# A change to a kernel

A Trainium2 kernel in Tile. Each change is traced through the code before it is run; then its result is given, and at the end why.

## The inputs

From the reference program:

~~~python
D_MODEL = 1024
BATCH = 1
SEQ = 1024
DEPTH = 1
N_META = 16
MLA_HEADS = 8
Q_LORA = 768
KV_LORA = 256
QK_NOPE = 128
QK_ROPE = 64
V_HEAD = 128
ROPE_THETA = 10000.0
Q_BLOCK = 128
NEG_INF = -1e30
SSD_INNER = 2 * D_MODEL
SSD_HEAD_DIM = 64
SSD_HEADS = SSD_INNER // SSD_HEAD_DIM
SSD_GROUPS = 4
SSD_HEADS_PER_GROUP = SSD_HEADS // SSD_GROUPS
SSD_STATE = 128
SSD_CONV = 4
SSD_CONV_DIM = SSD_INNER + 2 * SSD_GROUPS * SSD_STATE
CHUNK = 128
DT_MIN = 0.001
DT_MAX = 0.1
D_FF = 2816
FFN_CONV = 3
LN_EPS = 1e-5
RMS_EPS = 1e-6
DEEPNORM_ALPHA = (2 * DEPTH) ** 0.25
DEEPNORM_BETA = (8 * DEPTH) ** -0.25
IN_SIZES = (Q_LORA, KV_LORA, QK_ROPE, SSD_INNER, SSD_CONV_DIM, SSD_HEADS, D_MODEL, D_MODEL)
IN_COLS = sum(IN_SIZES)
kernel_name = "hybrid_mla_ssd_gated_deepnorm"
_first_inputs = setup_inputs
_narrow_inputs = setup_inputs
~~~

The reference program's inputs, by name, type and shape:

~~~text
x: float32 [1, 1024, 1024]
meta_tokens: float32 [16, 1024]
emb_ln_g: float32 [1024]
emb_ln_b: float32 [1024]
w_in: float32 [1, 1024, 8288]
q_norm_g: float32 [1, 768]
w_q_b: float32 [1, 768, 1536]
kv_norm_g: float32 [1, 256]
w_kv_b: float32 [1, 256, 2048]
w_o_attn: float32 [1, 1024, 1024]
ssd_conv_w: float32 [1, 4, 3072]
ssd_conv_b: float32 [1, 3072]
dt_bias: float32 [1, 32]
a_log: float32 [1, 32]
d_skip: float32 [1, 32]
ssd_norm_g: float32 [1, 2048]
w_o_ssd: float32 [1, 2048, 1024]
w_out: float32 [1, 1024, 1024]
ln1_g: float32 [1, 1024]
ln1_b: float32 [1, 1024]
w_up: float32 [1, 1024, 5632]
ffn_conv_w: float32 [1, 3, 5632]
ffn_conv_b: float32 [1, 5632]
w_down: float32 [1, 2816, 1024]
ln2_g: float32 [1, 1024]
ln2_b: float32 [1, 1024]
~~~

## The kernel

This version passes the check below. Parts that the changes do not touch are left out, as marked.

~~~python
from contextlib import ExitStack
import numpy as np
import concourse.bass as bass
import concourse.tile as tile
from concourse import mybir
from concourse._compat import with_exitstack
F32 = mybir.dt.float32
F32R = mybir.dt.float32r
I32 = mybir.dt.int32
AF = mybir.ActivationFunctionType
ALU = mybir.AluOpType
AX = mybir.AxisListType
P = 128
D = 1024
NMETA = 16
SEQ = 1024
T = NMETA + SEQ
KT = D // P
Q_LORA, KV_LORA, ROPE = 768, 256, 64
HEADS = 8
SSD_INNER, GROUPS, STATE, SHEADS = 2048, 4, 128, 32
DFF = 2816
NFF = DFF // P
LN_EPS, RMS_EPS = 1e-5, 1e-6
ALPHA = 2.0 ** 0.25
SCALE = (128 + 64) ** -0.5
NEG = -1e30
C0 = (0, 348, 696)
C1 = (348, 696, 1040)
E0 = (0, 344, 692)
NEED = 14
OUT0 = NMETA
S = 116
NSC = 9
QT = []
for _c, _sizes in ((0, (111, 111, 112)), (1, (116, 116, 116)), (2, (115, 115, 114))):
    _t = max(C0[_c], NEED)
    for _m in _sizes:
        QT.append((_c, _t, _m))
        _t += _m
    assert _t == C1[_c]
O_Q, O_KV, O_PE = 0, 768, 1024
O_Z = 1088
O_X = O_Z + SSD_INNER
O_B = O_X + SSD_INNER
O_C = O_B + GROUPS * STATE
O_DT = O_C + GROUPS * STATE
O_GA = O_DT + SHEADS
O_GS = O_GA + D
B_Q, B_KV, B_DT = 0, 6, 8
B_B, B_C, B_X, B_Z, B_GA, B_GS = 9, 13, 17, 33, 49, 57
N_WIN = 65
_VC = {}
_n = 0
for _name, _w in (("emb_g", 8), ("emb_b", 8), ("q_g", 6), ("kv_g", 2), ("cw", 96), ("cb", 24),
                  ("sg", 16), ("dsk", 16), ("ln1_g", 8), ("ln1_b", 8), ("fw", 132), ("fb", 44),
                  ("dtb", 1), ("alog", 1)):
    _VC[_name] = _n
    _n += _w
NVC = _n
_CC = {}
_n = 0
for _name, _w in (("ident", 128), ("smask", 116), ("sel", 32), ("rot", 128), ("dup", 128), ("duprot", 128),
                  ("amask", 116)):
    _CC[_name] = _n
    _n += _w
NCC = _n
NCC1 = _CC["rot"]
FF_PARTS = ((0, 2), (2, 6), (6, 10), (10, 14), (14, 18), (18, 22))
G_ATT = 3
MAGIC = float(0x5F3759DF)
LOG1P = [1.0 / (2 * k + 1) for k in range(9)]
@with_exitstack
def tile_hybrid(ctx: ExitStack, tc: tile.TileContext, x, vecs, consts, cos, sin, win, wqb, wk, wv,
                woa, wos, wout, wup, wdn, ln2, out, dbg=None, stop=None):
    nc = tc.nc
    PS = bass.MemoryType.PSUM
    cp = ctx.enter_context(tc.tile_pool(name="const", bufs=1))
    wp = ctx.enter_context(tc.tile_pool(name="w", bufs=2))
    psum = {}
    def cut_psum(g):
        if psum:
            psum["s"].close()
        psum["s"] = ctx.enter_context(ExitStack())
        for k, b in (("g", g), ("c", 8 - g)):
            psum[k] = psum["s"].enter_context(tc.tile_pool(name=f"ps{k}", bufs=b, space=PS, reuse_waits="tile"))
    cut_psum(3)
    dr = ctx.enter_context(tc.tile_pool(name="dr", bufs=1, space=bass.MemoryType.DRAM))
    def dump(name, ap):
        if dbg is not None and name in dbg:
            nc.sync.dma_start(dbg[name], ap)
    V = cp.tile([P, NVC], F32, name="V")
    K = cp.tile([P, NCC1], F32, name="K")
    nc.scalar.dma_start(K, consts[:, :NCC1])
    nc.scalar.dma_start(V, vecs)
    ident = K[:, _CC["ident"]:_CC["ident"] + P]
    smask = K[:S, _CC["smask"]:_CC["smask"] + S]
    def vec(name, i=0, rows=P):
        return V[:rows, _VC[name] + i:_VC[name] + i + 1]
    ones = cp.tile([P, P], F32, name="ones")
    nc.vector.memset(ones, 1.0)
    sel = cp.tile([64, 32], F32R, name="sel")
    nc.scalar.copy(sel, K[:64, _CC["sel"]:_CC["sel"] + 32])
    hv = {}
    for nm in ("dsk", "sg"):
        hv[nm] = cp.tile([P, 16], F32, name=f"half_{nm}")
        nc.vector.tensor_scalar(hv[nm], V[:, _VC[nm]:_VC[nm] + 16], 0.5, None, ALU.mult)
    def f32(ap):
        return ap.bitcast(F32)
    def load_w(src, kt, ncol=P):
        with tc.high_priority():
            raw = wp.tile([P, KT * P], F32, name="wraw", tag="wraw", bufs=2)
            nc.sync.dma_start(raw[:, :kt * ncol], src)
            per = 512 // ncol
            parts = -(-kt // per)
            per = -(-kt // parts)
            res = []
            for k0 in range(0, kt, per):
                n = min(per, kt - k0)
                h = wp.tile([P, 512], F32R, name="wh", tag="wh", bufs=4)
                l = wp.tile([P, 512], F32R, name="wl", tag="wl", bufs=4)
                r = raw[:, k0 * ncol:(k0 + n) * ncol]
                nc.scalar.copy(h[:, :n * ncol], r)
                nc.vector.tensor_sub(l[:, :n * ncol], r, f32(h[:, :n * ncol]))
                for j in range(n):
                    res.append((h[:, j * ncol:(j + 1) * ncol], l[:, j * ncol:(j + 1) * ncol]))
        return res
    def mm3(ps, lhs, rhs):
        n = len(lhs)
        for k in range(n):
            (ah, al), (bh, bl) = lhs[k], rhs[k]
            nc.tensor.matmul(ps, ah, bh, start=(k == 0), stop=False)
            nc.tensor.matmul(ps, al, bh, start=False, stop=False)
            nc.tensor.matmul(ps, ah, bl, start=False, stop=(k == n - 1))
    def gtile():
        return psum["g"].tile([P, 512], F32, name="g", tag="g")
    def ctile():
        return psum["c"].tile([P, 512], F32, name="c", tag="c")
    def split(H, L, src):
        nc.scalar.copy(H, src)
        nc.vector.tensor_sub(L, src, f32(H))
    def rsqrt(r, v, t):
        nc.scalar.activation(r, v, AF.Ln)
        nc.scalar.activation(r, r, AF.Exp, scale=-0.5)
        nc.vector.tensor_mul(t, r, r)
        nc.vector.tensor_mul(t, t, v)
        nc.vector.tensor_scalar(t, t, -0.5, 1.5, ALU.mult, ALU.add)
        nc.vector.tensor_mul(r, r, t)
    def rsqrt_small(r, v, t):
        nc.vector.tensor_scalar(r.bitcast(I32), v.bitcast(I32), -0.5, MAGIC, ALU.mult, ALU.add)
        for _ in range(3):
            nc.vector.tensor_mul(t, r, r)
            nc.vector.tensor_mul(t, t, v)
            nc.vector.tensor_scalar(t, t, -0.5, 1.5, ALU.mult, ALU.add)
            nc.vector.tensor_mul(r, r, t)
    def pool(name, bufs, side=None):
        return tc.tile_pool(name=name, bufs=bufs, side=side, reuse_waits="tile")
    def dtile(name, shape):
        return dr.tile(shape, F32, name=name)
# ... lines 160 to 168 left out
    sp = ctx.enter_context(tc.tile_pool(name="ssdc", bufs=1))
    tok = sp.tile([S, NSC, 64], F32, name="tok")
    cd = sp.tile([P, NSC, 32], F32, name="cd")
    def lo(c):
        return max(C0[c], NEED)
    h = [[None] * 3 for _ in range(KT)]
    def hs(c, t0, t1):
        return [tuple(a[:, t0 - E0[c]:t1 - E0[c]] for a in h[k][c]) for k in range(KT)]
    eX = ctx.enter_context(ExitStack())
    px = eX.enter_context(pool("px", 48, "right"))
    def xtile(dt=F32R):
        return px.tile([P, 352], dt, name="a", tag="a")
# ... lines 181 to 185 left out
    for c in range(3):
        n = C1[c] - E0[c]
        m = P
        starts = [E0[c] + min(i * m, n - m) for i in range(3)]
        mv = pa.tile([P, 3, 2], F32, name="mv", tag="mv")
        toks = []
        for i, t0 in enumerate(starts):
            xt = pa.tile([P, D], F32, name="xt", tag="xt", bufs=4)
            with tc.high_priority():
                nc.sync.dma_start(xt, x[t0:t0 + P])
            st = pa.tile([P, 2, 6], F32, name="st", tag="st")
            for j in range(2):
                nc.vector.bn_stats(st[:m, j], xt[:m, 512 * j:512 * j + 512])
            nc.vector.bn_aggr(mv[:m, i], st[:m].rearrange("p a b -> p (a b)"))
            toks.append((xt, t0 - E0[c]))
        ve = pa.tile([P, 3], F32, name="ve", tag="ve")
        rs = pa.tile([P, 3], F32, name="rs", tag="rs")
        nw = pa.tile([P, 3], F32, name="nw", tag="nw")
        nc.vector.tensor_scalar(ve[:m], mv[:m, :, 1:2].rearrange("p a o -> p (a o)"), LN_EPS, None, ALU.add)
        rsqrt_small(rs[:m], ve[:m], nw[:m])
        for i, (xt, _) in enumerate(toks):
            nc.vector.tensor_scalar(xt[:m], xt[:m], mv[:m, i, 0:1], rs[:m, i:i + 1], ALU.subtract, ALU.mult)
        for f in range(KT):
            ps = ctile()
            for xt, o in toks:
                nc.tensor.transpose(ps[:, o:o + m], xt[:m, f * P:(f + 1) * P], ident[:m, :m])
            H = py1.tile([P, 352], F32R, name="h", tag="h")
            L = py1.tile([P, 352], F32R, name="h", tag="h")
            t = pa.tile([P, 352], F32, name="ht", tag="ht", bufs=2)
# ... lines 215 to 225 left out
    def square_sum(ss, c, src, n):
        if ss[c] is None:
            ss[c] = p1.tile([P, 348], F32, name="lss", tag="lss", bufs=4)
            nc.scalar.activation(ss[c][:, :n], src, AF.Square)
        else:
            sq = p1.tile([P, 348], F32, name="lsq", tag="lsq", bufs=2)
            nc.scalar.activation(sq[:, :n], src, AF.Square)
            nc.vector.tensor_add(ss[c][:, :n], ss[c][:, :n], sq[:, :n])
    def rms_factor(r, ss, n, width):
        ps = ctile()
        nc.tensor.matmul(ps[:, :n], ones, ss[:, :n], start=True, stop=True)
        v = p1.tile([P, 348], F32, name="lv", tag="lv", bufs=1)
        nc.vector.tensor_scalar(v[:, :n], ps[:, :n], 1.0 / width, RMS_EPS, ALU.mult, ALU.add)
        rsqrt(r, v[:, :n], ss[:, :n])
    qlat = [[None] * 3 for _ in range(6)]
    ss = [None] * 3
    for m in range(6):
        W = load_w(win[B_Q + m], KT)
        for c in range(3):
# ... lines 245 to 247 left out
            H, L = xtile(), xtile()
# ... lines 249 to 252 left out
    qn_r = pq.tile([P, T], F32, name="qn_r")
# ... lines 254 to 257 left out
    raw = {}
    for m in range(2):
        W = load_w(win[B_KV + m], KT)
        for c in range(3):
# ... lines 262 to 264 left out
            q = p1.tile([P, 348], F32, name="lat", tag="lat", bufs=6)
# ... lines 266 to 268 left out
    for c in range(3):
        n = C1[c] - C0[c]
        r = p1.tile([P, 348], F32, name="lr", tag="lr", bufs=1)
        rms_factor(r[:, :n], ss[c], n, KV_LORA)
        for m in range(2):
            q = raw[m, c]
            nc.vector.scalar_tensor_tensor(q[:, :n], q[:, :n], vec("kv_g", m), r[:, :n], ALU.mult, ALU.mult)
            H, L = xtile(), xtile()
            split(H[:, :n], L[:, :n], q[:, :n])
            kvlat[m][c] = (H, L)
    W = load_w(win[B_DT], KT)
    for c in range(3):
        n = C1[c] - C0[c]
        ps = gtile()
        mm3(ps[:, :n], W, hs(c, C0[c], C1[c]))
        k = p1.tile([P, 348], F32, name="kr", tag="kr", bufs=1)
# ... lines 285 to 294 left out
    K1 = p2.tile([P, NCC - NCC1], F32, name="K1")
# ... lines 296 to 298 left out
    cost = p2.tile([P, T], F32, name="cost")
    sint = p2.tile([P, T], F32, name="sint")
    nc.scalar.dma_start(cost, cos)
    nc.scalar.dma_start(sint, sin)
    kph = p2.tile([P, T], F32R, name="kph")
    kpl = p2.tile([P, T], F32R, name="kpl")
    for c in range(3):
        n = C1[c] - C0[c]
        sl = slice(C0[c], C1[c])
        k = p2.tile([64, 348], F32, name="krl", tag="qr", bufs=2)
# ... lines 309 to 312 left out
        t = p2.tile([P, 348], F32, name="rt", tag="rt", bufs=2)
        t2 = p2.tile([P, 348], F32, name="rt", tag="rt", bufs=2)
# ... lines 315 to 320 left out
    def projected(name, W, lat, kt, lo_, bufs, factor=None):
        res = []
        for c in range(3):
# ... lines 324 to 326 left out
            H = p2.tile([P, 348], F32R, name=name, tag=name, bufs=bufs)
            L = p2.tile([P, 348], F32R, name=name, tag=name, bufs=bufs)
            src = ps[:, :n]
            if factor is not None:
                t = p2.tile([P, 348], F32, name="rt", tag="rt", bufs=2)
# ... lines 332 to 336 left out
    for pr in range(HEADS // 2):
        W = load_w(wqb[HEADS + pr], 6)
        qst = [[], []]
        for c in range(3):
# ... lines 341 to 344 left out
            qr = p2.tile([P, 348], F32, name="qr", tag="qr", bufs=2)
# ... lines 346 to 348 left out
            t = p2.tile([P, 348], F32, name="rt", tag="rt", bufs=2)
# ... lines 350 to 352 left out
            for hh in range(2):
                st = p2.tile([P, 348], F32R, name="qst", tag="qst", bufs=8)
# ... lines 355 to 358 left out
        W = load_w(wv[pr], 2, 256)
        vt = []
        for j in range(NSC):
# ... lines 362 to 365 left out
            v = p2.tile([S, 256], F32, name="v", tag="v", bufs=12)
            nc.scalar.copy(v[:w], ps[:w, :256])
            vt.append(v)
        for hh in range(2):
# ... lines 370 to 372 left out
            if hd == HEADS - 1:
                for k in [HEADS - 2, *range(HEADS - 2)]:
                    for c in range(3):
# ... lines 376 to 378 left out
                        else:
                            of = p2.tile([P, 348], F32, name="of", tag="of", bufs=5)
                            nc.sync.dma_start(of[:, :n], o_d[k][:, lo(c):C1[c]])
                        H, L = xtile(), xtile()
                        split(H[:, :n], L[:, :n], of[:, :n])
                        oh[k][c] = (H[:, :n], L[:, :n])
            for c in range(3):
# ... lines 386 to 388 left out
                for _, q0, m in [t for t in QT if t[0] == c]:
                    nk = q0 + m
                    o = q0 - a0
                    mx, nm, rs, al, ri = (p2.tile([P, 4], F32, name=t_, tag=t_, bufs=4) for t_ in
                                          ("mx", "nm", "rs", "al", "ri"))
                    pts, kcs = [], []
                    for z in range(c + 1):
# ... lines 396 to 411 left out
                        pt = p2.tile([P, 348], F32, name="p", tag="p", bufs=12)
# ... lines 413 to 434 left out
                for j in range(nbmax):
# ... lines 436 to 442 left out
                    ptt = p2.tile([S, 348], F32, name="ptt", tag="ptt", bufs=4)
# ... lines 444 to 449 left out
                if hd < HEADS - 1:
                    ot = p2.tile([P, 348], F32, name="ot", tag="of", bufs=5)
# ... lines 452 to 456 left out
                else:
                    H, L = xtile(), xtile()
# ... lines 459 to 465 left out
    def ytile():
        return pyy.tile([P, 352], F32R, name="h", tag="h")
    with pool("B3", 1) as p3:
        yat = {}
        def o_proj(m):
            W = load_w(woa[m], KT)
            for c in range(3):
                n = C1[c] - lo(c)
                ps = gtile()
                mm3(ps[:, :n], W, [oh[k][c] for k in range(KT)])
                t = p3.tile([P, 348], F32, name="ya", tag="ya", bufs=12)
                nc.scalar.copy(t[:, :n], ps[:, :n])
                yat[m, c] = t
        def gate(blk, m, dst, use):
            W = load_w(win[blk + m], KT)
            for c in range(3):
                n = C1[c] - lo(c)
                ps = gtile()
                mm3(ps[:, :n], W, hs(c, lo(c), C1[c]))
                t = p3.tile([P, 348], F32, name="ga", tag="ga", bufs=4)
                nc.scalar.activation(t[:, :n], ps[:, :n], AF.Tanh, scale=0.5)
                if use is not None:
                    nc.vector.scalar_tensor_tensor(t[:, :n], t[:, :n], 1.0, use[m, c][:, :n], ALU.add, ALU.mult)
                nc.sync.dma_start(dst[m][:, lo(c):C1[c]], t[:, :n])
        for k in range(KT):
            for c in range(3):
                n = C1[c] - E0[c]
                of = p3.tile([P, 352], F32, name="hf", tag="hf", bufs=6)
                nc.sync.dma_start(of[:, :n], h_d[k][c][:, :n])
                H, L = ytile(), ytile()
# ... lines 496 to 503 left out
        na = p3.tile([64, 1], F32, name="na")
        nc.scalar.activation(na, vec("alog", 0, 64), AF.Exp)
        nc.vector.tensor_scalar(na, na, -1.0, None, ALU.mult)
        lastm = p3.tile([64, NSC, 32], F32R, name="lastm")
        on64 = p3.tile([64, P], F32R, name="on64")
        nc.scalar.copy(on64, ones[:64])
        N = 348
        for c in range(3):
            n = C1[c] - C0[c]
            xx, dt, u, w, q = (p3.tile([64, N], F32, name=nm, tag=nm) for nm in ("xx", "dt", "u", "w", "q"))
# ... lines 514 to 533 left out
            hl = p3.tile([64, 3], F32R, name="hl", tag="hl")
            l3 = p3.tile([64, 3], F32, name="l3", tag="l3")
# ... lines 536 to 548 left out
        ps = ctile()
# ... lines 550 to 559 left out
    NB = 348
    with pool("C", 1) as p:
        acs = p.tile([64, 3 * 348], F32R, name="acs")
        for c in range(3):
            ct = p.tile([P, NB], F32, name="th", tag="th", bufs=4)
            nc.sync.dma_start(ct[:64], cs_d[:, C0[c]:C0[c] + NB])
            ch = p.tile([P, NB], F32R, name="chl", tag="th", bufs=4)
# ... lines 567 to 572 left out
        def conv(blk, ct, tag, bufs):
            W = load_w(win[blk], KT)
            res = []
            for c in range(3):
# ... lines 577 to 580 left out
                t = p.tile([P, NB], F32, name=tag, tag=tag, bufs=bufs)
# ... lines 582 to 587 left out
                th = p.tile([P, NB], F32, name="th", tag="th", bufs=4)
# ... lines 589 to 594 left out
        for g in range(GROUPS):
# ... lines 596 to 598 left out
            for b in range(3):
# ... lines 600 to 602 left out
                bk = p.tile([S, 3 * P], F32, name="btok", tag="btok", bufs=6)
# ... lines 604 to 609 left out
                ck = p.tile([S, NB], F32, name="cbt", tag="cbt", bufs=6)
# ... lines 611 to 615 left out
            for i in range(4):
# ... lines 617 to 619 left out
                sel2 = p.tile([64, P], F32R, name="sel2", tag="sel2", bufs=2)
# ... lines 621 to 624 left out
                for b in range(3):
# ... lines 626 to 630 left out
                    xd = p.tile([S, 3, 2, 64], F32, name="xd", tag="xd", bufs=2)
# ... lines 632 to 634 left out
                    xe = p.tile([S, 3, 2, 64], F32, name="xe", tag="xe", bufs=2)
                    nst = 3 if b < 2 else 2
                    G = []
                    for hh in range(2):
# ... lines 639 to 642 left out
                        G_ = p.tile([S, NB], F32, name="G", tag="G", bufs=4)
# ... lines 644 to 661 left out
                    for k in range(nst):
                        starts.append(prev)
                        nx = p.tile([P, P], F32, name="pv", tag="pv", bufs=6)
# ... lines 665 to 682 left out
                    y = p.tile([P, NB], F32, name="y", tag="y", bufs=4)
                    nc.scalar.activation(y[:, :n], ea[:, :n], AF.Exp)
                    z0 = S if b == 0 else 0
                    nc.vector.scalar_tensor_tensor(y[:, z0:n], yo[:, z0:n], 0.25, y[:, z0:n], ALU.mult, ALU.mult)
                    nc.vector.tensor_add(y[:, z0:n], y[:, z0:n], yd[:, z0:n])
                    dv = hv["dsk"][:, ti:ti + 1]
                    if b == 0:
                        nc.vector.scalar_tensor_tensor(y[:, off:S], xc[b][:, off:S], dv, yd[:, off:S], ALU.mult, ALU.add)
                    nc.vector.scalar_tensor_tensor(y[:, z0:n], xc[b][:, z0:n], dv, y[:, z0:n], ALU.mult, ALU.add)
                    zp = gtile()
                    mm3(zp[:, :n - off], Wz, hs(b, lo(b), C1[b]))
                    tz = p.tile([P, NB], F32, name="tz", tag="th", bufs=4)
                    nc.scalar.activation(tz[:, off:n], zp[:, :n - off], AF.Tanh, scale=0.5)
                    nc.vector.scalar_tensor_tensor(tz[:, off:n], tz[:, off:n], 1.0, zp[:, :n - off], ALU.add, ALU.mult)
                    nc.vector.tensor_mul(y[:, off:n], y[:, off:n], tz[:, off:n])
                    nc.sync.dma_start(y_d[ti][:, lo(b):C1[b]], y[:, off:n])
                    if i == 0:
                        ssq[b] = p.tile([P, NB], F32, name="ssq", tag="ssq", bufs=5)
                        nc.scalar.activation(ssq[b][:, off:n], y[:, off:n], AF.Square)
                    else:
                        nc.scalar.activation(tz[:, off:n], y[:, off:n], AF.Square)
                        nc.vector.tensor_add(ssq[b][:, off:n], ssq[b][:, off:n], tz[:, off:n])
            for b in range(3):
                n = C1[b] - C0[b]
                off = lo(b) - C0[b]
                ps = ctile()
                nc.tensor.matmul(ps[:, off:n], ones, ssq[b][:, off:n], start=True, stop=True)
                v = p.tile([P, NB], F32, name="v", tag="th", bufs=4)
                nc.vector.tensor_scalar(v[:, off:n], ps[:, off:n], 0.25 / 512, RMS_EPS, ALU.mult, ALU.add)
                r = ssq[b]
                rsqrt(r[:, off:n], v[:, off:n], p.tile([P, NB], F32, name="nwt", tag="th", bufs=4)[:, off:n])
                nc.sync.dma_start(rr_d[g][:, lo(b):C1[b]], r[:, off:n])
    if stop == "C":
        return
    h1 = [[None] * 3 for _ in range(KT)]
    pt = ctx.enter_context(pool("T", 16))
    def ttile(name):
        return pt.tile([P, 352], F32, name=name, tag="t")
    with pool("Dd", 1) as p:
        def ext(c):
            a0 = max(E0[c], NEED)
            return a0, C1[c] - a0, a0 - E0[c]
        yh = {}
        def load_y(c):
            a0, n, _ = ext(c)
            for g in range(GROUPS):
                rt = p.tile([P, 352], F32, name="rr", tag="rr", bufs=2)
                nc.sync.dma_start(rt[:, :n], rr_d[g][:, a0:C1[c]])
                for ti in range(4 * g, 4 * g + 4):
                    yt = p.tile([P, 352], F32, name="yl", tag="yl", bufs=3)
                    nc.sync.dma_start(yt[:, :n], y_d[ti][:, a0:C1[c]])
                    nc.vector.scalar_tensor_tensor(yt[:, :n], yt[:, :n], hv["sg"][:, ti:ti + 1], rt[:, :n],
                                                   ALU.mult, ALU.mult)
                    H = p.tile([P, 352], F32R, name="yh", tag="yh", bufs=34)
                    L = p.tile([P, 352], F32R, name="yh", tag="yh", bufs=34)
                    split(H[:, :n], L[:, :n], yt[:, :n])
                    yh[ti] = (H[:, :n], L[:, :n])
        def ln1_begin(rs, sm, n):
            mp = ctile()
            nc.tensor.matmul(mp[:, :n], ones, sm[:, :n], start=True, stop=True)
            mu = ttile("mu")
            nc.scalar.activation(mu[:, :n], mp[:, :n], AF.Copy, scale=1.0 / D)
            for m in range(KT):
                r = rs[m]
                nc.vector.tensor_sub(r[:, :n], r[:, :n], mu[:, :n])
                if m == 0:
                    nc.scalar.activation(sm[:, :n], r[:, :n], AF.Square)
                else:
                    sq = ttile("sq")
                    nc.scalar.activation(sq[:, :n], r[:, :n], AF.Square)
                    nc.vector.tensor_add(sm[:, :n], sm[:, :n], sq[:, :n])
            vp = ctile()
            nc.tensor.matmul(vp[:, :n], ones, sm[:, :n], start=True, stop=True)
            v = mu
            nc.vector.tensor_scalar(v[:, :n], vp[:, :n], 1.0 / D, LN_EPS, ALU.mult, ALU.add)
            rd = sm
            rsqrt(rd[:, :n], v[:, :n], ttile("nw")[:, :n])
            return rd
        for c in range(3):
            a0, n, off = ext(c)
            load_y(c)
            mix = []
            for m in range(KT):
                W = load_w(wos[m, :, :KT * P], KT) + load_w(wos[m, :, KT * P:], KT)
                ps = gtile()
                mm3(ps[:, :n], W, [yh[k] for k in range(16)])
                t = p.tile([P, 352], F32, name="ts", tag="yl", bufs=3)
                ml = p.tile([P, 352], F32, name="ml", tag="ml", bufs=2)
                nc.sync.dma_start(t[:, :n], ts_d[m][:, a0:C1[c]])
                nc.sync.dma_start(ml[:, :n], m1_d[m][:, a0:C1[c]])
                nc.vector.scalar_tensor_tensor(t[:, :n], t[:, :n], 1.0, ps[:, :n], ALU.add, ALU.mult)
                nc.vector.tensor_add(t[:, :n], t[:, :n], ml[:, :n])
                H = p.tile([P, 352], F32R, name="mx", tag="mx", bufs=17)
                L = p.tile([P, 352], F32R, name="mx", tag="mx", bufs=17)
                nc.scalar.activation(H[:, :n], t[:, :n], AF.Copy, scale=0.5)
                nc.vector.scalar_tensor_tensor(L[:, :n], t[:, :n], 0.5, f32(H[:, :n]), ALU.mult, ALU.subtract)
                mix.append((H[:, :n], L[:, :n]))
            rs = []
            sm = ttile("sm")
            for m in range(KT):
                W = load_w(wout[m], KT)
                ps = gtile()
                mm3(ps[:, :n], W, mix)
                r = ttile("r")
                H, L = h[m][c]
                nc.vector.scalar_tensor_tensor(r[:, :n], f32(H[:, off:off + n]), ALPHA, ps[:, :n], ALU.mult, ALU.add)
                nc.vector.scalar_tensor_tensor(r[:, :n], f32(L[:, off:off + n]), ALPHA, r[:, :n], ALU.mult, ALU.add)
                if m == 1:
                    nc.vector.tensor_add(sm[:, :n], rs[0][:, :n], r[:, :n])
                elif m > 1:
                    nc.vector.tensor_add(sm[:, :n], sm[:, :n], r[:, :n])
                rs.append(r)
            rd = ln1_begin(rs, sm, n)
            for m in range(KT):
                r = rs[m]
                nc.vector.scalar_tensor_tensor(r[:, :n], r[:, :n], vec("ln1_g", m), rd[:, :n], ALU.mult, ALU.mult)
                H, L = ytile(), ytile()
                nc.scalar.activation(H[:, off:off + n], r[:, :n], AF.Identity, bias=vec("ln1_b", m))
                nc.vector.scalar_tensor_tensor(L[:, off:off + n], r[:, :n], vec("ln1_b", m), f32(H[:, off:off + n]),
                                               ALU.add, ALU.subtract)
                h1[m][c] = (H, L)
    if dbg is not None and "h1" in dbg:
        for m in range(KT):
            for c in range(3):
                nc.sync.dma_start(dbg["h1"][m, :, lo(c):C1[c]], f32(h1[m][c][0][:, lo(c) - E0[c]:C1[c] - E0[c]]))
    if stop == "D":
        return
    with pool("px2", 50) as px2, pool("E", 2) as p:
        def xtile(dt=F32R):
            return px2.tile([P, 352], dt, name="a", tag="a")
        g2 = p.tile([P, D], F32, name="g2", bufs=1)
        b2 = p.tile([P, D], F32, name="b2", bufs=1)
        nc.gpsimd.dma_start(g2, ln2[0:1].broadcast_to([P, D]))
        nc.gpsimd.dma_start(b2, ln2[1:2].broadcast_to([P, D]))
        F0 = [max(C0[c], OUT0) for c in range(3)]
        acc = [[xtile(F32) for _ in range(3)] for _ in range(KT)]
        for pi, (f0, f1) in enumerate(FF_PARTS):
            dh = []
            for f in range(f0, f1):
                uv = []
                for half in range(2):
                    ti = f + half * NFF
                    W = load_w(wup[ti], KT)
                    row = []
                    for c in range(3):
                        n = C1[c] - F0[c]
                        e = F0[c] - 2 - E0[c]
                        ps = gtile()
                        mm3(ps[:, :n + 2], W, [tuple(a[:, e:e + n + 2] for a in h1[k][c]) for k in range(KT)])
                        t = ttile("u")
                        nc.scalar.activation(t[:, :n], ps[:, 2:n + 2], AF.Identity, bias=vec("fb", ti),
                                             scale=vec("fw", 2 * 44 + ti))
                        for s in (1, 2):
                            nc.vector.scalar_tensor_tensor(t[:, :n], ps[:, 2 - s:n + 2 - s], vec("fw", (2 - s) * 44 + ti),
                                                           t[:, :n], ALU.mult, ALU.add)
                        if half == 0:
                            nc.scalar.activation(t[:, :n], t[:, :n], AF.Silu)
                        row.append(t)
                    uv.append(row)
                dr_ = []
                for c in range(3):
                    n = C1[c] - F0[c]
                    a, b = uv[0][c], uv[1][c]
                    nc.vector.tensor_mul(a[:, :n], a[:, :n], b[:, :n])
                    H, L = xtile(), xtile()
                    nc.scalar.copy(H[:, :n], a[:, :n])
                    nc.vector.tensor_sub(L[:, :n], a[:, :n], f32(H[:, :n]))
                    dr_.append((H[:, :n], L[:, :n]))
                dh.append(dr_)
            last = pi == len(FF_PARTS) - 1
            kt = f1 - f0
            def down(m, c, W):
                n = C1[c] - F0[c]
                ps = gtile()
                mm3(ps[:, :n], W, [dh[k][c] for k in range(kt)])
                A = acc[m][c]
                if pi == 0:
                    H, L = h1[m][c]
                    e = F0[c] - E0[c]
                    nc.vector.scalar_tensor_tensor(A[:, :n], f32(H[:, e:e + n]), ALPHA, ps[:, :n], ALU.mult, ALU.add)
                    nc.vector.scalar_tensor_tensor(A[:, :n], f32(L[:, e:e + n]), ALPHA, A[:, :n], ALU.mult, ALU.add)
                else:
                    nc.vector.tensor_add(A[:, :n], A[:, :n], ps[:, :n])
            if not last:
                for m in range(KT):
                    W = load_w(wdn[m, :, f0 * P:f1 * P], kt)
                    for c in range(3):
                        down(m, c, W)
            else:
                for c in range(3):
                    for m in range(KT):
                        W = load_w(wdn[m, :, f0 * P:f1 * P], kt)
                        down(m, c, W)
                    n = C1[c] - F0[c]
                    for o, w in [(0, n % P)] + [(n % P + P * j, P) for j in range(n // P)]:
                        tps = []
                        for q in range(2):
                            tp = ctile()
                            for j in range(4):
                                nc.tensor.transpose(tp[:w, j * P:(j + 1) * P], acc[4 * q + j][c][:, o:o + w], ident)
                            tps.append(tp)
                        st = p.tile([P, 2, 6], F32, name="st", tag="st")
                        for q in range(2):
                            nc.vector.bn_stats(st[:w, q], tps[q][:w])
                        mv = p.tile([P, 4], F32, name="mv", tag="mv")
                        nc.vector.bn_aggr(mv[:w, :2], st[:w].rearrange("p a b -> p (a b)"))
                        rs, ve, nw = (p.tile([P, 1], F32, name=nm, tag=nm) for nm in ("rs", "ve", "nw"))
                        nc.vector.tensor_scalar(ve[:w], mv[:w, 1:2], LN_EPS, None, ALU.add)
                        rsqrt_small(rs[:w], ve[:w], nw[:w])
                        nc.vector.scalar_tensor_tensor(nw[:w], mv[:w, 0:1], -1.0, rs[:w], ALU.mult, ALU.mult)
                        yt = p.tile([P, D], F32, name="yt", tag="yt", bufs=1)
                        for q in range(2):
                            nc.scalar.activation(yt[:w, 512 * q:512 * q + 512], tps[q][:w], AF.Identity,
                                                 bias=nw[:w], scale=rs[:w])
                        nc.vector.tensor_mul(yt[:w], yt[:w], g2[:w])
                        nc.vector.tensor_add(yt[:w], yt[:w], b2[:w])
                        r0 = F0[c] + o - OUT0
                        nc.sync.dma_start(out[r0:r0 + w], yt[:w])
def _blocks(w, cols, kt, ncol=P):
    b = w[:, cols].reshape(kt, P, len(cols))
    return np.ascontiguousarray(b.transpose(1, 0, 2).reshape(P, kt * len(cols)))
def _prepare(inp):
    inp = {k: np.asarray(v) for k, v in inp.items()}
    r = np.arange
    w_in = inp["w_in"][0]
    cols = [r(O_Q + i * P, O_Q + (i + 1) * P) for i in range(6)]
    cols += [r(O_KV + i * P, O_KV + (i + 1) * P) for i in range(2)]
    cols += [np.concatenate([r(O_DT, O_DT + 32), r(O_DT, O_DT + 32), r(O_PE, O_PE + 64)])]
    for o, n in ((O_B, 4), (O_C, 4), (O_X, 16), (O_Z, 16), (O_GA, 8), (O_GS, 8)):
        cols += [r(o + i * P, o + (i + 1) * P) for i in range(n)]
    win = np.stack([_blocks(w_in, c, KT) for c in cols])
    wq = inp["w_q_b"][0]
    cols = [r(h * 192, h * 192 + 128) for h in range(HEADS)]
    cols += [np.concatenate([r(2 * p * 192 + 128, 2 * p * 192 + 192), r((2 * p + 1) * 192 + 128, (2 * p + 1) * 192 + 192)])
             for p in range(HEADS // 2)]
    wqb = np.stack([_blocks(wq, c, 6) for c in cols])
    wkv = inp["w_kv_b"][0]
    wk = np.stack([_blocks(wkv, r(h * 256, h * 256 + 128), 2) for h in range(HEADS)])
    wv = np.stack([_blocks(wkv, np.concatenate([r(2 * p * 256 + 128, 2 * p * 256 + 256),
                                                r((2 * p + 1) * 256 + 128, (2 * p + 1) * 256 + 256)]), 2)
                   for p in range(HEADS // 2)])
    def full(w, n, kt):
        return np.stack([_blocks(w, r(i * P, (i + 1) * P), kt) for i in range(n)])
    woa = full(inp["w_o_attn"][0], KT, KT)
    wos = full(inp["w_o_ssd"][0], KT, 16)
    wout = full(inp["w_out"][0], KT, KT)
    wup = full(inp["w_up"][0], 2 * NFF, KT)
    wdn = full(inp["w_down"][0], KT, NFF)
    vecs = np.zeros((P, NVC), np.float32)
    def put(name, v):
        v = v.reshape(-1, P).T
        vecs[:, _VC[name]:_VC[name] + v.shape[1]] = v
    put("emb_g", inp["emb_ln_g"])
    put("emb_b", inp["emb_ln_b"])
    put("q_g", inp["q_norm_g"][0])
    put("kv_g", inp["kv_norm_g"][0])
    put("cw", inp["ssd_conv_w"][0])
    put("cb", inp["ssd_conv_b"][0])
    put("sg", inp["ssd_norm_g"][0])
    put("dsk", np.repeat(inp["d_skip"][0], 64))
    put("ln1_g", inp["ln1_g"][0])
    put("ln1_b", inp["ln1_b"][0])
    put("fw", inp["ffn_conv_w"][0])
    put("fb", inp["ffn_conv_b"][0])
    for k, nm in (("dtb", "dt_bias"), ("alog", "a_log")):
        vecs[:64, _VC[k]] = np.concatenate([inp[nm][0], inp[nm][0]])
    ln2 = np.stack([inp["ln2_g"][0], inp["ln2_b"][0]])
    consts = np.zeros((P, NCC), np.float32)
    def cput(name, rows, v):
        consts[rows, _CC[name]:_CC[name] + v.shape[1]] = v
# ... lines 953 to 957 left out
    z = np.zeros((64, 64), np.float32)
    cput("ident", slice(0, P), eye)
    cput("rot", slice(0, P), np.block([[rot, z], [z, rot]]))
    cput("dup", slice(0, 64), np.concatenate([eye[:64, :64]] * 2, 1))
# ... lines 962 to 971 left out
    return {"x": np.concatenate([inp["meta_tokens"], inp["x"].reshape(SEQ, D)], 0), "vecs": vecs, "consts": consts, "cos": cos, "sin": sin, "win": win, "wqb": wqb, "wk": wk, "wv": wv,
            "woa": woa, "wos": wos, "wout": wout, "wup": wup, "wdn": wdn, "ln2": ln2}
def kernel(**inputs):
    import concourse.bacc as _bacc
    import concourse.tile as _tile
    from concourse.bass_utils import run_bass_kernel_spmd as _run
    arrays = _prepare(inputs)
    nc = _bacc.Bacc("TRN2", target_bir_lowering=False, num_devices=1)
    aps = {k: nc.dram_tensor(k, a.shape, mybir.dt.from_np(a.dtype), kind="ExternalInput").ap() for k, a in arrays.items()}
    o = nc.dram_tensor("out", (SEQ, D), F32, kind="ExternalOutput").ap()
    with _tile.TileContext(nc) as tc:
        tile_hybrid(tc, *[aps[k] for k in arrays], o)
    r = _run(nc, [arrays], core_ids=[0])
    return r.results[0]["out"].reshape(1, SEQ, D)
~~~

## The check

Each version is built for the chip and then run in the instruction-level simulator with its race detector on. The run must end, and the outputs must be finite and agree with the reference within bounds. A version can fail by a data race, a semaphore race, a deadlock, NaN or inf, wrong values, a read of memory that it has not written, or a refusal by the build. The simulator fills memory that was never written with NaN and refuses most reads of bytes that still belong to an earlier tile. Tile gives a tile its slot at its first write; tiles of one tag take their slots in the order in which the code first writes them, while other ready work may be reordered; a deadlock over slots is found when the kernel is built.

## Change 1, to the kernel above

~~~diff
--- before.py
+++ after.py
@@ -68,11 +68,13 @@
 NCC1 = _CC["rot"]
 FF_PARTS = ((0, 2), (2, 6), (6, 10), (10, 14), (14, 18), (18, 22))
 G_ATT = 3
+DCUT = ((0, 256), (256, 512), (512, 768), (768, 1024))
+YTB = 1
 MAGIC = float(0x5F3759DF)
 LOG1P = [1.0 / (2 * k + 1) for k in range(9)]
 @with_exitstack
 def tile_hybrid(ctx: ExitStack, tc: tile.TileContext, x, vecs, consts, cos, sin, win, wqb, wk, wv,
-                woa, wos, wout, wup, wdn, ln2, out, dbg=None, stop=None):
+                woa, wos, wout, wup, wdn, wdl, ln2, out, dbg=None, stop=None):
     nc = tc.nc
     PS = bass.MemoryType.PSUM
     cp = ctx.enter_context(tc.tile_pool(name="const", bufs=1))
@@ -815,89 +817,104 @@
         nc.gpsimd.dma_start(g2, ln2[0:1].broadcast_to([P, D]))
         nc.gpsimd.dma_start(b2, ln2[1:2].broadcast_to([P, D]))
         F0 = [max(C0[c], OUT0) for c in range(3)]
+        NF = [C1[c] - F0[c] for c in range(3)]
         acc = [[xtile(F32) for _ in range(3)] for _ in range(KT)]
-        for pi, (f0, f1) in enumerate(FF_PARTS):
+        def up(ti, c, W):
+            n = NF[c]
+            e = F0[c] - 2 - E0[c]
+            ps = gtile()
+            mm3(ps[:, :n + 2], W, [tuple(a[:, e:e + n + 2] for a in h1[k][c]) for k in range(KT)])
+            t = ttile("u")
+            nc.scalar.activation(t[:, :n], ps[:, 2:n + 2], AF.Identity, bias=vec("fb", ti),
+                                 scale=vec("fw", 2 * 44 + ti))
+            for s in (1, 2):
+                nc.vector.scalar_tensor_tensor(t[:, :n], ps[:, 2 - s:n + 2 - s], vec("fw", (2 - s) * 44 + ti),
+                                               t[:, :n], ALU.mult, ALU.add)
+            if ti < NFF:
+                nc.scalar.activation(t[:, :n], t[:, :n], AF.Silu)
+            return t
+        def glu(c, a, b):
+            n = NF[c]
+            nc.vector.tensor_mul(a[:, :n], a[:, :n], b[:, :n])
+            H, L = xtile(), xtile()
+            split(H[:, :n], L[:, :n], a[:, :n])
+            return H, L
+        for pi, (f0, f1) in enumerate(FF_PARTS[:-1]):
+            kt = f1 - f0
             dh = []
             for f in range(f0, f1):
                 uv = []
-                for half in range(2):
-                    ti = f + half * NFF
+                for ti in (f, f + NFF):
                     W = load_w(wup[ti], KT)
+                    uv.append([up(ti, c, W) for c in range(3)])
+                dh.append([glu(c, uv[0][c], uv[1][c]) for c in range(3)])
+            for m in range(KT):
+                W = load_w(wdn[m, :, f0 * P:f1 * P], kt)
+                for c in range(3):
+                    n = NF[c]
+                    ps = gtile()
+                    mm3(ps[:, :n], W, [tuple(a[:, :n] for a in dh[k][c]) for k in range(kt)])
+                    A = acc[m][c]
+                    if pi == 0:
+                        H, L = h1[m][c]
+                        e = F0[c] - E0[c]
+                        nc.vector.scalar_tensor_tensor(A[:, :n], f32(H[:, e:e + n]), ALPHA, ps[:, :n], ALU.mult, ALU.add)
+                        nc.vector.scalar_tensor_tensor(A[:, :n], f32(L[:, e:e + n]), ALPHA, A[:, :n], ALU.mult, ALU.add)
+                    else:
+                        nc.vector.tensor_add(A[:, :n], A[:, :n], ps[:, :n])
+        f0, f1 = FF_PARTS[-1]
+        wd = []
+        def last_down(c, dh):
+            if not wd:
+                for k in range(f1 - f0):
+                    raw = p.tile([P, D], F32, name="wdr", tag="yt", bufs=YTB)
+                    nc.sync.dma_start(raw, wdl[k])
                     row = []
-                    for c in range(3):
-                        n = C1[c] - F0[c]
-                        e = F0[c] - 2 - E0[c]
-                        ps = gtile()
-                        mm3(ps[:, :n + 2], W, [tuple(a[:, e:e + n + 2] for a in h1[k][c]) for k in range(KT)])
-                        t = ttile("u")
-                        nc.scalar.activation(t[:, :n], ps[:, 2:n + 2], AF.Identity, bias=vec("fb", ti),
-                                             scale=vec("fw", 2 * 44 + ti))
-                        for s in (1, 2):
-                            nc.vector.scalar_tensor_tensor(t[:, :n], ps[:, 2 - s:n + 2 - s], vec("fw", (2 - s) * 44 + ti),
-                                                           t[:, :n], ALU.mult, ALU.add)
-                        if half == 0:
-                            nc.scalar.activation(t[:, :n], t[:, :n], AF.Silu)
-                        row.append(t)
-                    uv.append(row)
-                dr_ = []
-                for c in range(3):
-                    n = C1[c] - F0[c]
-                    a, b = uv[0][c], uv[1][c]
-                    nc.vector.tensor_mul(a[:, :n], a[:, :n], b[:, :n])
-                    H, L = xtile(), xtile()
-                    nc.scalar.copy(H[:, :n], a[:, :n])
-                    nc.vector.tensor_sub(L[:, :n], a[:, :n], f32(H[:, :n]))
-                    dr_.append((H[:, :n], L[:, :n]))
-                dh.append(dr_)
-            last = pi == len(FF_PARTS) - 1
-            kt = f1 - f0
-            def down(m, c, W):
-                n = C1[c] - F0[c]
-                ps = gtile()
-                mm3(ps[:, :n], W, [dh[k][c] for k in range(kt)])
-                A = acc[m][c]
-                if pi == 0:
-                    H, L = h1[m][c]
-                    e = F0[c] - E0[c]
-                    nc.vector.scalar_tensor_tensor(A[:, :n], f32(H[:, e:e + n]), ALPHA, ps[:, :n], ALU.mult, ALU.add)
-                    nc.vector.scalar_tensor_tensor(A[:, :n], f32(L[:, e:e + n]), ALPHA, A[:, :n], ALU.mult, ALU.add)
-                else:
-                    nc.vector.tensor_add(A[:, :n], A[:, :n], ps[:, :n])
-            if not last:
-                for m in range(KT):
-                    W = load_w(wdn[m, :, f0 * P:f1 * P], kt)
-                    for c in range(3):
-                        down(m, c, W)
-            else:
-                for c in range(3):
-                    for m in range(KT):
-                        W = load_w(wdn[m, :, f0 * P:f1 * P], kt)
-                        down(m, c, W)
-                    n = C1[c] - F0[c]
-                    for o, w in [(0, n % P)] + [(n % P + P * j, P) for j in range(n // P)]:
-                        tps = []
-                        for q in range(2):
-                            tp = ctile()
-                            for j in range(4):
-                                nc.tensor.transpose(tp[:w, j * P:(j + 1) * P], acc[4 * q + j][c][:, o:o + w], ident)
-                            tps.append(tp)
-                        st = p.tile([P, 2, 6], F32, name="st", tag="st")
-                        for q in range(2):
-                            nc.vector.bn_stats(st[:w, q], tps[q][:w])
-                        mv = p.tile([P, 4], F32, name="mv", tag="mv")
-                        nc.vector.bn_aggr(mv[:w, :2], st[:w].rearrange("p a b -> p (a b)"))
-                        rs, ve, nw = (p.tile([P, 1], F32, name=nm, tag=nm) for nm in ("rs", "ve", "nw"))
-                        nc.vector.tensor_scalar(ve[:w], mv[:w, 1:2], LN_EPS, None, ALU.add)
-                        rsqrt_small(rs[:w], ve[:w], nw[:w])
-                        nc.vector.scalar_tensor_tensor(nw[:w], mv[:w, 0:1], -1.0, rs[:w], ALU.mult, ALU.mult)
-                        yt = p.tile([P, D], F32, name="yt", tag="yt", bufs=1)
-                        for q in range(2):
-                            nc.scalar.activation(yt[:w, 512 * q:512 * q + 512], tps[q][:w], AF.Identity,
-                                                 bias=nw[:w], scale=rs[:w])
-                        nc.vector.tensor_mul(yt[:w], yt[:w], g2[:w])
-                        nc.vector.tensor_add(yt[:w], yt[:w], b2[:w])
-                        r0 = F0[c] + o - OUT0
-                        nc.sync.dma_start(out[r0:r0 + w], yt[:w])
+                    for q0, q1 in DCUT:
+                        H, L = ytile(), ytile()
+                        split(H[:, :q1 - q0], L[:, :q1 - q0], raw[:, q0:q1])
+                        row.append((H, L))
+                    wd.append(row)
+            n = NF[c]
+            for o, w in [(0, n % P)] + [(n % P + P * j, P) for j in range(n // P)]:
+                tps = []
+                for qi, (q0, q1) in enumerate(DCUT):
+                    ps = gtile()
+                    tp = ps[:w, :q1 - q0]
+                    for k in range(f1 - f0):
+                        (ah, al), (bh, bl) = dh[k], wd[k][qi]
+                        ah, al = ah[:, o:o + w], al[:, o:o + w]
+                        bh, bl = bh[:, :q1 - q0], bl[:, :q1 - q0]
+                        nc.tensor.matmul(tp, ah, bh, start=(k == 0), stop=False)
+                        nc.tensor.matmul(tp, al, bh, start=False, stop=False)
+                        nc.tensor.matmul(tp, ah, bl, start=False, stop=False)
+                    for j in range(q0 // P, q1 // P):
+                        nc.tensor.matmul(tp[:, j * P - q0:(j + 1) * P - q0], acc[j][c][:, o:o + w], ident,
+                                         start=False, stop=(j == q1 // P - 1))
+                    tps.append(tp)
+                st = p.tile([P, len(DCUT), 6], F32, name="st", tag="st")
+                for q, tp in enumerate(tps):
+                    nc.vector.bn_stats(st[:w, q], tp)
+                mv = p.tile([P, 4], F32, name="mv", tag="mv")
+                nc.vector.bn_aggr(mv[:w, :2], st[:w].rearrange("p a b -> p (a b)"))
+                rs, ve, nw = (p.tile([P, 1], F32, name=nm, tag=nm) for nm in ("rs", "ve", "nw"))
+                nc.vector.tensor_scalar(ve[:w], mv[:w, 1:2], LN_EPS, None, ALU.add)
+                rsqrt_small(rs[:w], ve[:w], nw[:w])
+                nc.vector.scalar_tensor_tensor(nw[:w], mv[:w, 0:1], -1.0, rs[:w], ALU.mult, ALU.mult)
+                yt = p.tile([P, D], F32, name="yt", tag="yt", bufs=YTB)
+                for (q0, q1), tp in zip(DCUT, tps):
+                    nc.scalar.activation(yt[:w, q0:q1], tp, AF.Identity, bias=nw[:w], scale=rs[:w])
+                nc.vector.tensor_mul(yt[:w], yt[:w], g2[:w])
+                nc.vector.tensor_add(yt[:w], yt[:w], b2[:w])
+                r0 = F0[c] + o - OUT0
+                nc.sync.dma_start(out[r0:r0 + w], yt[:w])
+        for c in range(3):
+            dh = []
+            for f in range(f0, f1):
+                a = up(f, c, load_w(wup[f], KT))
+                b = up(f + NFF, c, load_w(wup[f + NFF], KT))
+                dh.append(glu(c, a, b))
+            last_down(c, dh)
 def _blocks(w, cols, kt, ncol=P):
     b = w[:, cols].reshape(kt, P, len(cols))
     return np.ascontiguousarray(b.transpose(1, 0, 2).reshape(P, kt * len(cols)))
@@ -928,6 +945,7 @@
     wout = full(inp["w_out"][0], KT, KT)
     wup = full(inp["w_up"][0], 2 * NFF, KT)
     wdn = full(inp["w_down"][0], KT, NFF)
+    wdl = np.stack([inp["w_down"][0][f * P:(f + 1) * P] for f in range(*FF_PARTS[-1])])
     vecs = np.zeros((P, NVC), np.float32)
     def put(name, v):
         v = v.reshape(-1, P).T
@@ -970,7 +988,7 @@
     cos = np.ascontiguousarray(np.cos(ang).astype(np.float32))
     sin = np.ascontiguousarray(np.sin(ang).astype(np.float32))
     return {"x": np.concatenate([inp["meta_tokens"], inp["x"].reshape(SEQ, D)], 0), "vecs": vecs, "consts": consts, "cos": cos, "sin": sin, "win": win, "wqb": wqb, "wk": wk, "wv": wv,
-            "woa": woa, "wos": wos, "wout": wout, "wup": wup, "wdn": wdn, "ln2": ln2}
+            "woa": woa, "wos": wos, "wout": wout, "wup": wup, "wdn": wdn, "wdl": wdl, "ln2": ln2}
 def kernel(**inputs):
     import concourse.bacc as _bacc
     import concourse.tile as _tile
~~~

### Trace

1. Hunks in order.
   - Constants `DCUT` (four 256-column cuts) and `YTB = 1`; a `wdl` parameter.
   - Stage E: `up` and `glu` replace the inline body, and parts 0 to 4 keep the old down-projection.
   - Last part: `last_down` loads `wdl[k]` into `wdr` (tag "yt"), splits it into `ytile()` pairs, and accumulates four `gtile()` banks per token block with `acc` added through `ident`. Then come layer norm and store, and the final loop runs chunk by chunk.
   - `_prepare`: `wdl` is built and put in the dict.

2. Argument order. `kernel` passes `[aps[k] for k in arrays]` by position. The dict has `"wdn": wdn, "wdl": wdl, "ln2": ln2` and the signature has `wdn, wdl, ln2, out`, so they line up. `wdl` stacks rows f*P..(f+1)*P of w_down for f = 18..21, shape (4, 128, 1024). `raw` is [128, 1024], so `wdl[k]` fits.

3. Parts 0 to 4. `up` for ti = f and ti = f + 22 computes the same conv, with Silu where `ti < NFF`, the old half 0. Per f it holds 3 + 3 "t" tiles of 16. `acc` takes 24 "a" slots, and a four-wide part takes 4*3*2 = 24 more, 48 of 50. The last part takes 8 per chunk. Nothing grows here.

4. Arithmetic of the new block. NF = 332, 348, 344, so the blocks have widths 76, 128, 128 for c=0, then 92 and 88 as the first width for the others. `matmul(tp, ah, bh)` has lhsT [128 f, w] and rhs [128 f, 256]: out [w, 256], the transposed product. `acc[j][c][:, o:o+w]` against `ident` gives acc transposed in columns j*128 - q0. For qi=1, j=2 and 3 land at 0 and 128; for qi=3, j=6 and 7 likewise.

5. Does `start=False` on the acc matmul add rather than overwrite? The k=0 matmul with `start=True` clears and then sets all 256 columns on the same w partitions. The Trainium skill's PSUM page states that a matmul without first_mm accumulates where the bit is set. Each group has its own bank, so no other start clears it. The sum is right.

6. Operands. F32R H and L come from `split`, which writes F32R tiles, and `acc` with `ident` are both F32. ScalarE and VectorE read PSUM and write SBUF. `bn_stats` on four 256-wide pieces gives st [w, 4, 6], aggregated as 24 values. All are legal in engine and memory.

7. The "yt" tag with one slot: four `wdr` tiles in turn, each freed once its eight splits have read it, then the `yt` tiles. Do the splits always finish? They write `ytile()` slots, so this depends on pool `pyy`.

8. Count the `pyy` slots. `wd` takes 4 k * 4 cuts * 2 = 32 tiles, read by every chunk's `last_down`, hence live to the end. `h1` holds 8*3*2 = 48 tiles in the same tag ("h"). At `last_down(0)`, chunk 0 of `h1` has had its last read in `up(21 + NFF, 0)`, so its 16 slots come free. Chunks 1 and 2 of `h1`, 32 tiles, are still read by `up(f, 1, ..)` and `up(f, 2, ..)`, later in the code. Peak need is 32 + 32 = 64 slots.

9. How many slots does `pyy` have? Its creation is left out, so it is bounded by space. Open per partition in E:
   - "px2": 50*1408 = 70400
   - "T": 16*1408 = 22528
   - "w": wraw 8192, wh 8192, wl 8192 = 24576
   - E: g2, b2 and yt, 4096 each = 12288
   - const: V 370*4 = 1480, K 276*4 = 1104, ones 512, sel 128, halves 128 = 3352
   - ssdc: tok 2304 + cd 1152 = 3456

   These sum to 136600. The Trainium skill's SBUF page gives about 208 KiB usable. That leaves about 76200, and 76200/1408 = 54 slots at most, before the small E tiles. `h1` alone requires 48 live at the end of Dd. So `pyy` lies between 48 and 54, short of 64.

10. Run `wd` with 48 slots. After chunk 0 is released, 16 are free: k=0 takes 8, k=1 takes 8, and k=2 finds none. With 54, 22 are free and k=2 stops after 6 tiles. The next H or L waits for an `h1` tile of chunk 1.

11. Can `up(.., 1, ..)` run ahead of the stalled split and free those tiles? It needs a `gtile()`, and tag "g" is first written in code order. `last_down(0)` writes 3 blocks * 4 = 12 "g" tiles before the first one of chunk 1. The two PSUM pools total 8 banks, so 12 cannot be outstanding at once. A block's "g" tiles are freed only after `nc.scalar.activation(yt..)`, which follows `bn_stats`, which follows k=2 and k=3 with `wd[2]` and `wd[3]`. So the first four "g" tiles never finish, the twelfth is never written, and chunk 1's `up` never starts. The wait is circular: wd[2] on `h1` of chunk 1, that on `up(18, 1)`, that on a "g" slot, that on `wd[2]`.

12. Also the bank count: `tps` keeps four "g" banks live at once, because all four activations need `mv` over all four. `cut_psum(3)` is the only printed call; with three "g" banks the fourth `gtile()` would wait for the first, itself a cycle. Whether an omitted line recuts to four or more cannot be seen, so this finding is secondary. The old code held its two `tps` in "c".

13. Weighing. Indices, numerics and argument order hold. The slot shortage in `pyy` follows from space and does not depend on schedule, and tag order prevents reordering from escaping it; the bank shortage may add a second cycle. Both surface as a slot deadlock when the kernel is built, before any value is computed. The forecast is a deadlock.

Verdict before the run: it deadlocks (chance of passing: 6 in 100).

### Result

The version deadlocked.

~~~text
DeadlockException: Deadlock detected!
Tile wh_26652 (needed by I-26654, InstTensorCopy from kernel.py::125) is waiting for a slot of tag 'wh' (without tag= or offset=, a tile's tag is its name) of pool 'w' (bufs=4); all of that tag's slots are held by wh_26568, wh_26572, wh_26608, wh_26612.
Tile wraw_26734 (needed by I-26735, InstDMACopy from kernel.py::115) is waiting for a slot of tag 'wraw' (without tag= or offset=, a tile's tag is its name) of pool 'w' (bufs=2); all of that tag's slots are held by wraw_26650, wraw_26690.
Tile g_26332 (needed by I-26333, InstMatmult from kernel.py::888) is waiting for a slot of tag 'g' (without tag= or offset=, a tile's tag is its name) of pool 'psg' (bufs=3); all of that tag's slots are held by g_26287, g_26302, g_26317.
Tile wdr_26269 (needed by I-26270, InstDMACopy from kernel.py::871) is waiting for a slot of tag 'yt' of pool 'E' (bufs=1); all of that tag's slots are held by wdr_26251.
Tile h_26253 (needed by I-26255, InstTensorCopy from kernel.py::142) is waiting for a slot of tag 'h' (without tag= or offset=, a tile's tag is its name) of pool 'py' (bufs=48); all of that tag's slots are held by h_19041, h_19042, h_19046, h_19047, h_19051, h_19052, h_19056, h_19057, h_19061, h_19062, h_19066, h_19067, h_19071, h_19072, h_19076, h_19077, h_20189, h_20190, h_20194, h_20195, h_20199, h_20200, h_20204, h_20205, h_20209, h_20210, h_20214, h_20215, h_20219, h_20220, h_20224, h_20225, h_26217, h_26218, h_26221, h_26222, h_26225, h_26226, h_26229, h_26230, h_26235, h_26236, h_26239, [cut]
If the tiles on a line above must be live at the same time, raise bufs= for their tag or give some of them another tag.
  line 1000, in kernel: with _tile.TileContext(nc) as tc:
~~~

## Trying a fix

Steps 8 to 11 found it: `h_26253` waits in `py` (bufs=48) behind 32 `h1` tiles and 16 of `wd`; the holder list is cut. Step 12 holds too: `g_26332` is the fourth bank against bufs=3. Repair: place half of `wd` in `px2`, the banks in "c".

~~~diff
--- before.py
+++ after.py
@@ -872,5 +872,6 @@
                     row = []
                     for q0, q1 in DCUT:
-                        H, L = ytile(), ytile()
+                        wt = ytile if k < 2 else xtile
+                        H, L = wt(), wt()
                         split(H[:, :q1 - q0], L[:, :q1 - q0], raw[:, q0:q1])
                         row.append((H, L))
@@ -880,5 +881,5 @@
                 tps = []
                 for qi, (q0, q1) in enumerate(DCUT):
-                    ps = gtile()
+                    ps = ctile()
                     tp = ps[:w, :q1 - q0]
                     for k in range(f1 - f0):
~~~

`py` then holds 32 + 16 = 48 tiles, exactly its slots. `px2` holds 24 of `acc`, 8 of `dh` and 16 of `wd`, 48 of 50; chunk 1's later `dh` tiles wait only for chunk 0's matmuls. With "g" at 3 banks, "c" has 8 - 3 = 5 for four live ones. No pool grows. The remaining risk is a fault the deadlock hid, such as the F32 `acc` matmul inside an F32R group, or statistics over four pieces; both look sound. Chance of passing: 88 in 100.

The patched version passed the check.

The pass confirms that both shortages are gone and that the unequal F32 and F32R operands of one PSUM group stay within bounds; the patched version was not run on a chip. The patch cures the fault. Neither hunk was run alone. Given up is room for overlap: `px2` keeps 2 slots beside chunk 0's `dh`, and "c" one bank beside four live ones. The change itself stays whole.

## Why change 1 failed

The deciding rule, that tiles of one tag take slots in code order, is a given of the check: the "g" tiles that chunk 1's `up` calls need come after the stalled ones, and the "h" slots of chunk 1 are freed only by those calls, so neither tag can free itself. Before the change nothing new was written into "h" in stage E, and `tps` held two "c" banks, with weights passing through "wh" and "wl".

On a chip. The build stops while the instructions are being ordered, so no program exists and nothing reaches a chip.

The trace in hindsight. Steps 8, 10 and 11 decided it, and they hold: with 48 slots the first 16 `wd` tiles fit and the first of k=2 stops. False: step 7, "once its eight splits have read it"; `DCUT` has four cuts, so four `split` calls, with eight reads and eight tiles. Step 9 bounded the unseen pool size at 48 to 54; the message gives 48. Step 12 left open whether "g" still had three banks and called the finding secondary; the message gives `bufs=3`, so that cycle is real and enough by itself. The patched version takes the four banks from "c".

To carry over. When a change makes tiles stay live to the end in a tag already shared with live tiles, add to the new tiles the old ones whose last read comes later in the code, compare the sum with `bufs`, and where it is larger ask whether that read can run while the new tiles wait. When statistics over several PSUM tiles come before any tile's last read, count those tiles against the banks of their tag.
